# A change to a kernel

A Trainium2 kernel in Tile for eight cores. Each change is traced through the code before it is run; then its result is given, and at the end why.

## The reference

~~~python
import math
import jax, jax.numpy as jnp
from jax import lax
import numpy as np
D_MODEL = 2048
BATCH = 1
SEQ = 512
DEPTH = 1
CHUNK = 64
LEFT_CHUNKS = 8
BAND = LEFT_CHUNKS + 1
N_HEADS = 16
HEAD_DIM = 64
ATTN_WIDTH = N_HEADS * HEAD_DIM
MAX_REL = 128
POOL_WINDOWS = (2, 4, 8, 16)
N_POOL_GROUPS = len(POOL_WINDOWS)
POOL_WIDTH = D_MODEL // 2
POOL_GROUP = POOL_WIDTH // N_POOL_GROUPS
IN_WIDTH = 3 * ATTN_WIDTH + POOL_WIDTH + 2 * D_MODEL
D_FF = ((8 * D_MODEL + 3 * 256 - 1) // (3 * 256)) * 256
EPS = 1e-6
NEG_INF = -1e30
kernel_name = "hybrid_chunk_attn_pool_gated_block"
def rms_norm(x, g):
    xf = x.astype(jnp.float32)
    y = xf * lax.rsqrt(jnp.mean(xf * xf, axis=-1, keepdims=True) + EPS)
    return (y * g.astype(jnp.float32)).astype(x.dtype)
def chunked_rel_attention(q, k, v, rel_bias):
    B, S, _ = q.shape
    nc = S // CHUNK
    qc = q.reshape(B, nc, CHUNK, N_HEADS, HEAD_DIM)
    pad = ((0, 0), (LEFT_CHUNKS * CHUNK, 0), (0, 0))
    kp = jnp.pad(k, pad).reshape(B, nc + LEFT_CHUNKS, CHUNK, N_HEADS, HEAD_DIM)
    vp = jnp.pad(v, pad).reshape(B, nc + LEFT_CHUNKS, CHUNK, N_HEADS, HEAD_DIM)
    band_idx = jnp.arange(nc)[:, None] + jnp.arange(BAND)[None, :]
    kb = kp[:, band_idx].reshape(B, nc, BAND * CHUNK, N_HEADS, HEAD_DIM)
    vb = vp[:, band_idx].reshape(B, nc, BAND * CHUNK, N_HEADS, HEAD_DIM)
    scale = 1.0 / math.sqrt(HEAD_DIM)
    s = jnp.einsum('bnihd,bnjhd->bhnij', qc, kb).astype(jnp.float32) * scale
    i = jnp.arange(CHUNK)
    j = jnp.arange(BAND * CHUNK)
    dist = LEFT_CHUNKS * CHUNK + i[:, None] - j[None, :]
    rel_idx = jnp.clip(dist, -MAX_REL, MAX_REL) + MAX_REL
    bias = rel_bias.astype(jnp.float32)[:, rel_idx]
    key_pos = (jnp.arange(nc)[:, None] - LEFT_CHUNKS) * CHUNK + j[None, :]
    valid = key_pos >= 0
    s = s + bias[None, :, None]
    s = jnp.where(valid[None, None, :, None, :], s, NEG_INF)
    p = jax.nn.softmax(s, axis=-1).astype(v.dtype)
    o = jnp.einsum('bhnij,bnjhd->bnihd', p, vb)
    return o.reshape(B, S, ATTN_WIDTH)
def multiscale_pool(u, pool_w, pool_scale):
    B, S, _ = u.shape
    uf = u.astype(jnp.float32)
    cs = jnp.concatenate([jnp.zeros((B, 1, POOL_WIDTH), jnp.float32),
                          jnp.cumsum(uf, axis=1)], axis=1)
    t = jnp.arange(S)
    outs = []
    for g, w in enumerate(POOL_WINDOWS):
        sl = slice(g * POOL_GROUP, (g + 1) * POOL_GROUP)
        lo = jnp.maximum(t + 1 - w, 0)
        cnt = (t + 1 - lo).astype(jnp.float32)[None, :, None]
        mean = (cs[:, 1:, sl] - cs[:, lo, sl]) / cnt
        outs.append(mean - uf[..., sl])
    d = jnp.stack(outs, axis=2).astype(u.dtype)
    y = jnp.einsum('bsgc,gce->bsge', d, pool_w).reshape(B, S, POOL_WIDTH)
    return y * pool_scale
def swiglu(h, w_gate_up, w_down):
    gu = h @ w_gate_up
    gate, up = gu[..., :D_FF], gu[..., D_FF:]
    return (jax.nn.silu(gate) * up) @ w_down
def setup_float32(seed: int = 0) -> dict:
    key = jax.random.key(0)
    ks = jax.random.split(key, 16)
    f32 = jnp.float32
    def nrm(k, shape, fan_in):
        return jax.random.normal(k, shape, f32) * (fan_in ** -0.5)
    def gain(k, shape):
        return 1.0 + 0.02 * jax.random.normal(k, shape, f32)
    return {
        "x": jax.random.normal(ks[0], (BATCH, SEQ, D_MODEL), f32),
        "norm_mix": gain(ks[1], (DEPTH, D_MODEL)),
        "w_in": nrm(ks[2], (DEPTH, D_MODEL, IN_WIDTH), D_MODEL),
        "rel_bias": 0.1 * jax.random.normal(ks[3], (DEPTH, N_HEADS, 2 * MAX_REL + 1), f32),
        "pool_w": nrm(ks[4], (DEPTH, N_POOL_GROUPS, POOL_GROUP, POOL_GROUP), POOL_GROUP),
        "pool_scale": gain(ks[5], (DEPTH, POOL_WIDTH)),
        "w_branch_a": nrm(ks[6], (DEPTH, ATTN_WIDTH, D_MODEL), ATTN_WIDTH),
        "w_branch_b": nrm(ks[7], (DEPTH, POOL_WIDTH, D_MODEL), POOL_WIDTH),
        "w_out": nrm(ks[8], (DEPTH, D_MODEL, D_MODEL), D_MODEL),
        "norm_ffn": gain(ks[9], (DEPTH, D_MODEL)),
        "w_gate_up": nrm(ks[10], (DEPTH, D_MODEL, 2 * D_FF), D_MODEL),
        "w_down": nrm(ks[11], (DEPTH, D_FF, D_MODEL), D_FF),
        "norm_final": gain(ks[12], (D_MODEL,)),
    }
def reference_float32(x, norm_mix, w_in, rel_bias, pool_w, pool_scale, w_branch_a, w_branch_b,
              w_out, norm_ffn, w_gate_up, w_down, norm_final):
    a0 = 3 * ATTN_WIDTH
    a1 = a0 + POOL_WIDTH
    a2 = a1 + D_MODEL
    for l in range(DEPTH):
        h = rms_norm(x, norm_mix[l])
        z = h @ w_in[l]
        q = z[..., :ATTN_WIDTH]
        k = z[..., ATTN_WIDTH:2 * ATTN_WIDTH]
        v = z[..., 2 * ATTN_WIDTH:a0]
        u = z[..., a0:a1]
        gate_a = jax.nn.sigmoid(z[..., a1:a2])
        gate_b = jax.nn.sigmoid(z[..., a2:])
        y_a = chunked_rel_attention(q, k, v, rel_bias[l])
        y_b = multiscale_pool(u, pool_w[l], pool_scale[l])
        merged = gate_a * (y_a @ w_branch_a[l]) + gate_b * (y_b @ w_branch_b[l])
        x = x + merged @ w_out[l]
        x = x + swiglu(rms_norm(x, norm_ffn[l]), w_gate_up[l], w_down[l])
    return rms_norm(x, norm_final)
_drawn_inputs = setup_float32
def setup_float32(seed=0):
    import zlib
    import numpy as np
    out = dict(_drawn_inputs(seed))
    spreads = {}
    factors = {'norm_mix': 5.199,
     'rel_bias': 8.0,
     'pool_scale': 5.705,
     'norm_ffn': 14.193,
     'norm_final': 8.448}
    for name, (base, spread) in spreads.items():
        noise = np.random.default_rng([zlib.crc32(name.encode()), seed]).standard_normal(out[name].shape)
        drawn = base * np.exp(spread * noise) if base else spread * noise
        out[name] = __import__('jax').numpy.asarray(drawn.astype(out[name].dtype))
    for name, factor in factors.items():
        out[name] = (out[name] * factor).astype(out[name].dtype)
    return out
def setup_inputs():
    return {k: jnp.asarray(v).astype(jnp.bfloat16) for k, v in setup_float32(0).items()}
def reference(**inputs):
    out = reference_float32(**{k: v.astype(jnp.float32) for k, v in inputs.items()})
    return jax.tree.map(lambda v: v.astype(jnp.bfloat16), out)
~~~

## The kernel

This version passes the check below. Lines that stand in the diff are not repeated here, as marked.

~~~python
import math
from contextlib import ExitStack
import ml_dtypes
import numpy as np
import concourse.bass as bass
import concourse.tile as tile
# ... lines 7 to 12 stand in the diff
ALL = ("core_a", "core_b", "hbm")
GROUPS = [list(range(8))]
D = 2048
S = 512
FF = 5632
FFC = 704
EPS = 1e-6
def input_shard_spec():
    return {
        "w_branch_a": (None, None, ALL),
        "w_branch_b": (None, None, ALL),
        "w_out": (None, None, ALL),
# ... lines 25 to 32 stand in the diff
            n = min(t + 1, w)
            for s in range(max(0, t + 1 - w), t + 1):
                band[g, s, 0, t] += 1.0 / n
                band[g, s, 1, t] += 1.0 / w
            band[g, t, 0, t] -= 1.0
# ... lines 38 to 49 stand in the diff
    out = outs[0][0]
    pid = nc.partition_id(engines=[mybir.EngineType.SP])
    es = ExitStack()
    with es:
        cp = es.enter_context(tc.sbuf_pool(name="cp", bufs=1))
        wp = es.enter_context(tc.sbuf_pool(name="wp", bufs=1))
        rp = es.enter_context(tc.sbuf_pool(name="rp", bufs=1))
        sp = es.enter_context(tc.sbuf_pool(name="sp", bufs=2))
        ps = es.enter_context(tc.psum_pool(name="ps", bufs=1))
        def mm_ps(nm="mm"):
# ... lines 60 to 69 stand in the diff
        nc.gpsimd.affine_select(out=ident, in_=ident, compare_op=ALU.is_equal, fill=0.0, base=0, pattern=[[-1, 128]],
                                channel_multiplier=1)
        wa = wp.tile([128, 8, 256], BF, name="wa")
# ... lines 73 to 79 stand in the diff
        mpay = [rp.tile([128, 512], BF, name=f"mpay{h}") for h in range(2)]
        xpay = [rp.tile([128, 516], BF, name=f"xpay{h}") for h in range(2)]
        Rb = cp.tile([128, 512], F32, name="Rb")
        R2b = cp.tile([128, 512], F32, name="R2b")
        rcol = cp.tile([128, 4], F32, name="rcol")
        tg = cp.tile([128, 2, 4, 256], BF, name="tg")
        x1 = [cp.tile([128, 2, 256], BF, name=f"x1_{h}") for h in range(2)]
        aT = [cp.tile([128, 6, 256], BF, name=f"aT{h}") for h in range(2)]
        gv = cp.tile([16, 128], BF, name="gv")
        gv2 = cp.tile([10, 128], BF, name="gv2")
        gT = cp.tile([128, 26], F32, name="gT")
        gfin = cp.tile([128, 256], BF, name="gfin")
# ... lines 92 to 97 stand in the diff
        s1p = s1.enter_context(tc.sbuf_pool(name="s1p", bufs=1))
        xT = s1p.tile([128, 16, 512], BF, name="xT")
        win = s1p.tile([128, 16, 1024], BF, name="win")
        qk = s1p.tile([128, 2, 512], BF, name="qk")
        vu = s1p.tile([128, 4, 256], BF, name="vu")
# ... lines 103 to 109 stand in the diff
        xr = [s1p.tile([128, 2048], BF, name=f"xr{t}", tag="xr", bufs=2) for t in range(4)]
        wb = s1p.tile([128, 8, 256], BF, name="wb")
        dp = es.enter_context(tc.tile_pool(name="dp", bufs=1, space=bass.MemoryType.DRAM))
        rbd = dp.tile([2, 512], BF, name="rbd")
        ld = nc.sync.dma_start
        lda = nc.scalar.dma_start
        def wcols(k0, n, ks=slice(0, 16)):
            return w_in[128 * ks.start:128 * ks.stop, bass.ds(pid * n + k0, n)].rearrange("(k p) n -> p k n", p=128)
        def loads_a():
            lda(out=gv[:], in_=ins["norm_mix"][0].rearrange("(k p) -> k p", p=128))
            for c in (0, 1024):
                ld(out=xr[0][:, c:c + 1024], in_=x[0:128, c:c + 1024])
            ld(out=xr[1][:], in_=x[128:256, :])
            ld(out=rbx[:, 0:257], in_=rb[bass.ds(pid * 2, 2), :])
            for k in range(0, 16, 4):
                ld(out=win[:, k:k + 4, 512:768], in_=wcols(4096, 256, slice(k, k + 4)))
            for k in range(0, 16, 8):
                ld(out=win[:, k:k + 8, 768:1024], in_=wcols(6144, 256, slice(k, k + 8)))
        def loads_b():
            nc.vector.tensor_copy(rfar[:], rbx[:, 256:257])
            nc.vector.tensor_scalar(rbx[:, 0:257], rbx[:, 0:257], rfar[:], 8.0, op0=ALU.subtract, op1=ALU.mult)
# ... lines 131 to 146 stand in the diff
            ld(out=gv2[0:8, :], in_=ins["pool_scale"][0].rearrange("(k p) -> k p", p=128))
            ld(out=gv2[8:10, :], in_=ins["norm_ffn"][0, bass.ds(pid * 256, 256)].rearrange("(k p) -> k p", p=128))
            ld(out=wb[:], in_=ins["w_branch_b"][0].rearrange("(k p) n -> p k n", p=128))
            ld(out=wa[:], in_=ins["w_branch_a"][0].rearrange("(k p) n -> p k n", p=128))
        wguv = ins["w_gate_up"][0]
        def load_gu(pieces):
            for c0, f0, w, k0, k1 in pieces:
                nc.gpsimd.memset(wgu[0:1, k0:k0 + 1, c0:c0 + 1], 0.0)
            for c0, f0, w, k0, k1 in pieces:
                ld(out=wgu[:, k0:k1, c0:c0 + w],
                   in_=wguv[k0 * 128:k1 * 128, bass.ds(pid * FFC + f0, w)].rearrange("(k p) n -> p k n", p=128))
        GA = [(0, 0, 704, k, k + 4) for k in range(0, 16, 4)]
        UP = [(768, FF, 640, k, k + 4) for k in range(0, 16, 4)]
        UL = [(704, FF + 640, 64, 0, 16)]
        mm = nc.tensor.matmul
        def rstd(dst, ss):
            nc.vector.tensor_scalar(dst, ss, 1.0 / D, EPS, op0=ALU.mult, op1=ALU.add)
            nc.gpsimd.tensor_tensor(dst, dst, mhalf[:, 0:dst.shape[-1]], ALU.pow)
        def rows_rep(cols):
            rxs = []
            for c in cols:
                hi = sp.tile([128, 128], BF, name="rxh", bufs=4)
                lo = sp.tile([128, 128], BF, name="rxl", bufs=4)
                nc.vector.tensor_copy(hi[:], c.to_broadcast([128, 128]))
                nc.vector.tensor_tensor(lo[:], c.to_broadcast([128, 128]), hi[:], ALU.subtract)
                rxs.append((hi, lo))
            return rxs
        def rows_bcast(dst, rxs):
            p = mm_ps("rbc")
            for i, (hi, lo) in enumerate(rxs):
                for n, rx in enumerate((hi, lo)):
                    mm(p[:, 128 * i:128 * (i + 1)], lhsT=rx[:], rhs=ident, start=(n == 0), stop=(n == 1))
            nc.vector.tensor_copy(dst, p[:, 0:256])
        def bc3(ap2, n):
            return ap2.unsqueeze(1).to_broadcast([128, n, ap2.shape[-1]])
        def warmup():
            p = mm_ps("warm")
            for _ in range(7):
                mm(p[:], lhsT=warm[:, 0:128], rhs=warm[:], start=True, stop=True)
        def gains(c0, gv):
            n = gv.shape[0]
            p = tr_ps("gtr")
            nc.tensor.transpose(p[:, 0:n], gv[:], ident[0:n, 0:n])
            nc.vector.tensor_copy(gT[:, c0:c0 + n], p[:, 0:n])
        def xpose(t, b):
            p = ps.tile([128, 1024], BF, tag="mm", bufs=6, name="xtr")
            for j in range(8):
                k = 8 * b + j
                nc.tensor.transpose(p[:, 128 * j:128 * (j + 1)], xr[t][:, 128 * k:128 * (k + 1)], ident)
            return p
        def xpose_dve(p, t, b, j):
            k = 8 * b + j
            g = gmix[:, k:k + 4].unsqueeze(2).to_broadcast([128, 4, 128])
            nc.vector.tensor_tensor(xT[:, k:k + 4, 128 * t:128 * (t + 1)],
                                    p[:, 128 * j:128 * j + 512].rearrange("p (k t) -> p k t", k=4), g, ALU.mult)
        def xpose_act(p, t, b):
            for j in range(8):
                k = 8 * b + j
                nc.scalar.activation(xT[:, k, 128 * t:128 * (t + 1)], p[:, 128 * j:128 * j + 128], ACT.Copy,
                                     scale=gmix[:, k:k + 1])
        def xstat(t):
            ss = sp.tile([128, 1], F32, name="ss")
            if t == 3:
                s2 = sp.tile([128, 2], F32, name="ss3", bufs=1)
                for i in range(2):
                    xv = xr[t][:, 1024 * i:1024 * i + 1024]
                    nc.vector.scalar_tensor_tensor(aT[i][:, 0:4, :].rearrange("p j t -> p (j t)"), xv, 1.0, xv,
                                                   op0=ALU.mult, op1=ALU.mult, accum_out=s2[:, i:i + 1])
                nc.vector.tensor_tensor(ss[:], s2[:, 0:1], s2[:, 1:2], ALU.add)
            else:
                nc.scalar.activation(sqj, xr[t][:], ACT.Square, accum_out=ss[:])
            rstd(rcol[:, t:t + 1], ss[:])
        def rb_half(hf):
            rows_bcast(Rb[:, 256 * hf:256 * hf + 256], rows_rep([rcol[:, 2 * hf + i:2 * hf + i + 1] for i in range(2)]))
        def proj(p, hf, c0, m, ks=range(16)):
            tk = slice(256 * hf, 256 * hf + 256)
            for k in ks:
                mm(p[:, 256 * m:256 * m + 256], lhsT=win[:, k, c0 + 128 * m:c0 + 128 * m + 128], rhs=xT[:, k, tk],
# ... lines 225 to 236 stand in the diff
            for k in range(16):
                c0 = 512 + 256 * ab + 128 * m
                mm(p[:, 0:256], lhsT=win[:, k, c0:c0 + 128], rhs=xT[:, k, tk], start=(k == 0), stop=(k == 15))
            return p
        def gate_evac(p, hf, ab, m):
            z = sp.tile([128, 256], F32, name="zg0", tag="zf")
            nc.vector.tensor_tensor(z[:], p[:, 0:256], Rb[:, 256 * hf:256 * hf + 256], ALU.mult)
            nc.scalar.activation(tg[:, hf, 2 * ab + m, :], z[:], ACT.Tanh, scale=0.5)
        Ps, PTs = {}, {}
        def scores(t):
            P = Ps[t] = s1p.tile([128, 2, 512], BF, name="P", bufs=2)
            nk = 128 * (t + 1)
            sps = []
            for h in range(2):
                s = mm_ps("sp")
                sps.append(s)
                hp = slice(64 * h, 64 * h + 64)
                mm(s[:, 0:nk], lhsT=qk[hp, 0, 128 * t:128 * t + 128], rhs=qk[hp, 1, 0:nk], start=True, stop=False)
            for h in range(2):
                s = sps[h]
                if t >= 1:
                    mm(s[:, nk - 256:nk - 128], lhsT=han[:, h, 1, :], rhs=anti, start=False, stop=False)
                mm(s[:, nk - 128:nk], lhsT=han[:, h, 0, :], rhs=anti, start=False, stop=True)
                mx = sp.tile([128, 1], F32, name="mx")
                nc.vector.tensor_reduce(mx[:], s[:, 0:nk], AX.X, ALU.max)
                nb = sp.tile([128, 1], F32, name="nb")
                nc.vector.tensor_scalar(nb[:], mx[:], -0.125, None, op0=ALU.mult)
                sm = sp.tile([128, 1], F32, name="sm")
                nc.scalar.activation(P[:, h, 0:nk], s[:, 0:nk], ACT.Exp, bias=nb[:], scale=0.125, accum_out=sm[:])
                rs = sp.tile([128, 1], F32, name="rs")
                nc.vector.reciprocal(rs[:], sm[:])
                nc.vector.tensor_scalar(P[:, h, 0:nk], P[:, h, 0:nk], rs[:], None, op0=ALU.mult)
        def ptrans(t):
            P = Ps[t]
            nk = 128 * (t + 1)
            pt = tr_ps("ptr")
            for h in range(2):
                for j in range(t + 1):
                    nc.tensor.transpose(pt[:, 512 * h + 128 * j:512 * h + 128 * j + 128], P[:, h, 128 * j:128 * j + 128], ident)
            PT = PTs[t] = s1p.tile([128, 2, 512], BF, name="PT", bufs=2)
            nc.vector.tensor_copy(PT[:, :, 0:nk], pt[:].rearrange("p (h k) -> p h k", h=2)[:, :, 0:nk])
        def pv(yp, t):
            PT = PTs[t]
            c0 = 128 * (t % 2)
            for h in range(2):
                for j in range(t + 1):
                    mm(yp[64 * h:64 * h + 64, c0:c0 + 128], lhsT=vu[:, j, 64 * h:64 * h + 64],
                       rhs=PT[:, h, 128 * j:128 * j + 128], start=(j == 0), stop=(j == t))
            mm(yp[:, 256 + c0:256 + c0 + 128], lhsT=vu[:, t, 128:256], rhs=band[:, 0 if t == 0 else 1, :],
               start=True, stop=(t == 0))
            if t >= 1:
                mm(yp[:, 256 + c0:256 + c0 + 128], lhsT=vu[:, t - 1, 128:256], rhs=band[:, 2, :], start=False, stop=True)
        def y_evac(yp, hf):
            nc.scalar.activation(ypay[hf][:], yp[:], ACT.Copy)
# ... lines 291 to 299 stand in the diff
            for a in range(2):
                for e in range(2):
                    mm(p[:, 256 * a:256 * a + 256], lhsT=pwT[:, e, 256 * g + 128 * a:256 * g + 128 * a + 128],
                       rhs=wb[:, 2 * g + e, :], start=(e == 0), stop=(e == 1))
            nc.scalar.activation(wc[:, 2 * g:2 * g + 2, :], p[:].rearrange("p (a n) -> p a n", a=2), ACT.Copy)
        def merge(hf):
            for m in range(2):
                pa, pb = mm_ps("pa"), mm_ps("pb")
                for k in range(8):
                    mm(pa[:, 0:256], lhsT=wa[:, k, 128 * m:128 * m + 128], rhs=yall[hf][:, k, 0:256], start=(k == 0), stop=(k == 7))
                for k in range(8):
                    mm(pb[:, 0:256], lhsT=wc[:, k, 128 * m:128 * m + 128], rhs=yall[hf][:, k, 256:512], start=(k == 0), stop=(k == 7))
                t1 = sp.tile([128, 256], F32, name="t1", tag="zf")
                t2 = sp.tile([128, 256], F32, name="t2", tag="zf")
                nc.vector.scalar_tensor_tensor(t1[:], tg[:, hf, m, :], 1.0, pa[:, 0:256], op0=ALU.add, op1=ALU.mult)
                nc.vector.scalar_tensor_tensor(t2[:], tg[:, hf, 2 + m, :], 1.0, pb[:, 0:256], op0=ALU.add, op1=ALU.mult)
                nc.vector.tensor_tensor(mpay[hf][:, 256 * m:256 * m + 256], t1[:], t2[:], ALU.add)
        def wout(hf):
# ... lines 318 to 344 stand in the diff
        def ffn_bcast(hf, r2):
            rows_bcast(R2b[:, 256 * hf:256 * hf + 256], r2)
        def gu_mm(hf, p, c, c0):
            for k in range(16):
                mm(p[:, c:c + 256], lhsT=wgu[:, k, c0:c0 + 128], rhs=xall[hf][:, k // 2, 256 * (k % 2):256 * (k % 2) + 256],
                   start=(k == 0), stop=(k == 15))
        def gu_last_mm(hf):
            p = mm_ps("gup")
            gu_mm(hf, p, 0, 640)
            return p
        def gu_last_evac(hf, p):
            tk = slice(256 * hf, 256 * hf + 256)
            z = sp.tile([128, 256], F32, name="zf5", tag="zf")
            nc.vector.tensor_tensor(z[:], p[:, 0:256], R2b[:, tk], ALU.mult)
            s = sp.tile([128, 256], F32, name="sf5", tag="sf")
            nc.scalar.activation(s[64:128, :], z[0:64, :], ACT.Silu)
            nc.vector.tensor_tensor(aT[hf][64:128, 5, :], s[64:128, :], z[64:128, :], ALU.mult)
        def gu_part(hf, j, p, gu):
            gu_mm(hf, p, 256 * gu, gu * 768 + 128 * j)
        def gu_tile_mm(hf, j):
            p = mm_ps("gup")
            for gu in range(2):
                gu_part(hf, j, p, gu)
            return p
        def gu_tile_evac(hf, j, p):
            tk = slice(256 * hf, 256 * hf + 256)
            z = sp.tile([128, 2, 256], F32, name="zf")
            nc.vector.tensor_tensor(z[:], p[:].rearrange("p (m t) -> p m t", m=2), bc3(R2b[:, tk], 2), ALU.mult)
            s = sp.tile([128, 256], F32, name="sf")
            nc.scalar.activation(s[:], z[:, 0, :], ACT.Silu)
            nc.vector.tensor_tensor(aT[hf][:, j, :], s[:], z[:, 1, :], ALU.mult)
        def gu_tile(hf, j):
            gu_tile_evac(hf, j, gu_tile_mm(hf, j))
        MAN = {mybir.EngineType.PE, mybir.EngineType.Pool, mybir.EngineType.Activation, mybir.EngineType.SP}
        with tc.manual_schedule(engines=MAN | {mybir.EngineType.DVE}):
            nc.scalar.activation(mpay[0][:, 0:1], warm[:, 0:1], ACT.Copy)
            loads_a()
            warmup()
            gains(0, gv)
            px = {}
            for t in range(2):
                for b in range(2):
                    px[t, b] = xpose(t, b)
            for j in (0, 4):
                for t in range(2):
                    xpose_dve(px[t, 0], t, 0, j)
            for t in range(2):
                xpose_act(px[t, 1], t, 1)
            loads_b()
            xstat(0)
            xstat(1)
# ... lines 396 to 404 stand in the diff
            rb_half(0)
            for ab in range(2):
                for m in range(2):
                    gate_evac(gp[ab][m], 0, ab, m)
            for h in range(2):
                nc.vector.memset(han[0:64, h, 0, 0:64], -1e30)
            p = mm_ps("qkp")
# ... lines 412 to 434 stand in the diff
                y_evac(yp, 0)
# ... lines 436 to 442 stand in the diff
                gains(16, gv2)
                fold_scale()
                vu_mm(2)
# ... lines 446 to 461 stand in the diff
                yp = mm_ps("yp")
                pv(yp, 2)
# ... lines 464 to 488 stand in the diff
                for j in range(2):
                    gu_part(0, j, pg[j], 0)
                ffn_bcast(0, r2)
                gu_last_evac(0, pl)
                sq = wout(1)
                gu_part(0, 0, pg[0], 1)
                gu_tile_evac(0, 0, pg[0])
                x_stats(1, sq)
                bcast(5, xall[1][:], xpay[1][:], xall[1][:])
                nc.gpsimd.memset(wdn[0:1, 0:41:8, 0:1], 0.0)
                nc.gpsimd.memset(wdn[64:65, 40:41, 0:1], 0.0)
                wdv = ins["w_down"][0]
                wd5 = wdv.rearrange("(c r) n -> r c n", c=8)
                for j in range(5):
                    ld(out=wdn[:, 8 * j:8 * j + 8, :], in_=wd5[128 * j:128 * j + 128, :, :])
                for e in range(2):
                    ld(out=wdn[64 * e:64 * e + 64, 40:44, :], in_=wd5[640:704, e::2, :])
                gu_part(0, 1, pg[1], 1)
                gu_tile_evac(0, 1, pg[1])
        def down_mm(t, c0, w):
            hf, i = t // 2, t % 2
            p = mm_ps("dn")
            tk = slice(128 * i, 128 * i + 128)
            for j in range(6):
                for c in range(8 if j < 5 else 4):
                    if j < 5:
                        lt = actall[hf][:, c, 256 * j + 128 * i:256 * j + 128 * i + 128]
                    else:
                        lt = hx[hf][:, 2 * c, tk]
                    mm(p[:, 0:w], lhsT=lt, rhs=wdn[:, 8 * j + c, c0:c0 + w], start=(j == 0 and c == 0), stop=(j == 5 and c == 3))
                if j == 0:
# ... lines 520 to 536 stand in the diff
                return cc.remote_dma_broadcast_einops(actall[hf][:, :, 512 * i:min(512 * i + 512, 1280)],
                                                      aT[hf][:, 2 * i:min(2 * i + 2, 5), :].rearrange("p j t -> p (j t)"),
                                                      remote_sem=cc.sems[hf], repeat="R p f -> S p R f")
            def send_last(hf):
                inc = cc.remote_dma_broadcast_einops(hx[hf][0:64, :, :], aT[hf][64:128, 5, :], remote_sem=cc.sems[2 + hf],
                                                     repeat="R p f -> S p R f")
# ... lines 543 to 564 stand in the diff
                for j in (2, 3):
                    gu_tile(0, j)
                r2 = ffn_rows(1)
                inc += send_act(0, 1)
                gu_tile(0, 4)
                inc += send_act(0, 2)
                cc.wait_inc(cc.sems[0], inc, acquire=[actall[0][:]])
                pl = gu_last_mm(1)
                ffn_bcast(1, r2)
                gu_last_evac(1, pl)
                send_last(1)
                inc = 0
                for i in range(3):
                    for j in range(2 * i, min(2 * i + 2, 5)):
                        gu_tile(1, j)
                    inc += send_act(1, i)
                cc.wait_inc(cc.sems[1], inc, acquire=[actall[1][:]])
            with tc.manual_schedule(engines={mybir.EngineType.PE, mybir.EngineType.Pool, mybir.EngineType.DVE,
# ... lines 583 to 601 stand in the diff
~~~

## The check

Each version is built for the chip and then run in the instruction-level simulator with its race detector on. The run must end, and the outputs must be finite and agree with the reference within bounds. A version can fail by a data race, a semaphore race, a deadlock, NaN or inf, wrong values, a read of memory that it has not written, or a refusal by the build. The simulator fills memory that was never written with NaN and refuses most reads of bytes that still belong to an earlier tile. Tile gives a tile its slot at its first write; tiles of one tag take their slots in the order in which the code first writes them, while other ready work may be reordered; a deadlock over slots is found when the kernel is built.

## Change 1, to the kernel above

~~~diff
--- before.py
+++ after.py
@@ -7,6 +7,7 @@
 from concourse import mybir
 BF = mybir.dt.bfloat16
 F32 = mybir.dt.float32
+I32 = mybir.dt.int32
 ACT = mybir.ActivationFunctionType
 ALU = mybir.AluOpType
 AX = mybir.AxisListType
@@ -25,8 +26,6 @@
         "w_down": (None, None, ALL),
     }
 def _consts():
-    ident = np.eye(128)
-    cb = np.concatenate([np.fliplr(ident), 2.0 * ident, np.ones((128, 2))], axis=1).astype(ml_dtypes.bfloat16)
     band = np.zeros((4, 128, 3, 128), np.float32)
     for g, w in enumerate((2, 4, 8, 16)):
         for t in range(128):
@@ -38,12 +37,10 @@
             band[g, t, 1, t] -= 1.0
             for s in range(t + 1 - w, 0):
                 band[g, 128 + s, 2, t] += 1.0 / w
-    return cb, band.reshape(4 * 128, 384).astype(ml_dtypes.bfloat16)
+    return band.reshape(4 * 128, 384).astype(ml_dtypes.bfloat16)
 def kernel(tc, ins, outs):
     nc = tc.nc
-    cb_np, band_np = _consts()
-    cb_d = nc.inline_tensor(cb_np, name="c_bf")
-    band_d = nc.inline_tensor(band_np, name="c_band")
+    band_d = nc.inline_tensor(_consts(), name="c_band")
     x = ins["x"][0]
     w_in = ins["w_in"][0]
     rb = ins["rel_bias"][0]
@@ -60,10 +57,10 @@
             return ps.tile([128, 512], F32, tag="mm", bufs=6, name=nm)
         def tr_ps(nm="tr"):
             return ps.tile([128, 1024], BF, tag="tr", bufs=2, name=nm)
-        cb = cp.tile([128, 258], BF, name="cb")
-        anti = cb[:, 0:128]
-        ident2 = cb[:, 128:256]
-        ones = cb[:, 256:257]
+        anti_t = cp.tile([128, 128], BF, name="anti")
+        anti = anti_t[:]
+        ones_t = cp.tile([128, 2], BF, name="ones")
+        ones = ones_t[:, 0:1]
         ident_t = cp.tile([128, 128], BF, name="ident")
         ident = ident_t[:]
         nc.gpsimd.memset(ident, 1.0)
@@ -73,7 +70,7 @@
         wc = wp.tile([128, 8, 256], BF, name="wc")
         wo = wp.tile([128, 16, 256], BF, name="wo")
         wgu = wp.tile([128, 16, 2 * FFC], BF, name="wgu")
-        mall = [rp.tile([128, 8, 516], BF, name=f"mall{h}") for h in range(2)]
+        mall = [rp.tile([128, 8, 520], BF, name=f"mall{h}") for h in range(2)]
         xall = [rp.tile([128, 8, 516], BF, name=f"xall{h}") for h in range(2)]
         yall = xall
         ypay = [rp.tile([128, 512], BF, name=f"ypay{h}") for h in range(2)]
@@ -92,6 +89,10 @@
         gmix, psc, gffn = gT[:, 0:16], gT[:, 16:24], gT[:, 24:26]
         mhalf = cp.tile([128, 2], F32, name="mhalf")
         nc.gpsimd.memset(mhalf[:], -0.5)
+        nc.gpsimd.memset(anti, 1.0)
+        nc.gpsimd.affine_select(out=anti, in_=anti, compare_op=ALU.is_equal, fill=0.0, base=-127, pattern=[[1, 128]],
+                                channel_multiplier=1)
+        nc.gpsimd.memset(ones_t[:], 1.0)
         warm = cp.tile([128, 512], BF, name="warm")
         nc.vector.memset(warm[:], 1.0)
         s1 = es.enter_context(ExitStack())
@@ -103,7 +104,7 @@
         han = s1p.tile([128, 2, 2, 128], BF, name="han")
         band = s1p.tile([128, 3, 128], BF, name="band")
         pwT = s1p.tile([128, 2, 1024], BF, name="pwT")
-        xo = cp.tile([128, 4, 256], BF, name="xo")
+        xo = cp.tile([128, 2, 512], BF, name="xo")
         rbx = ypay[1][0:2, :]
         rfar = s1p.tile([2, 1], F32, name="rfar")
         sqj = wc[:].rearrange("p k n -> p (k n)")
@@ -131,16 +132,17 @@
             nc.vector.memset(rbx[:, 257:512], 0.0)
             ld(out=rbd[:], in_=rbx)
             ld(out=win[:, :, 0:128], in_=wcols(0, 128))
-            ld(out=cb[:], in_=cb_d[:, :])
             src = rbd[0:1, 1:129]
             for h in range(2):
                 ld(out=han[:, h], in_=bass.AP(tensor=src.tensor, offset=src.offset + 512 * h, ap=[[1, 128], [128, 2], [1, 128]]))
             for k in range(0, 16, 8):
                 ld(out=win[:, k:k + 8, 128:256], in_=wcols(1024, 128, slice(k, k + 8)))
-            nc.sync.dma_start_transpose(out=xT[:, :, 256:512], in_=x[256:512, :])
+            for b in range(2):
+                nc.sync.dma_start_transpose(out=xT[:, 8 * b:8 * b + 8, 256:512], in_=x[256:512, 1024 * b:1024 * b + 1024])
             for n, c0 in enumerate((2048, 3072)):
                 ld(out=win[:, :, 256 + n * 128:384 + n * 128], in_=wcols(c0, 128))
             nc.sync.dma_start_transpose(out=pwT[:], in_=ins["pool_w"][0].rearrange("g c e -> (g c) e"))
+            nc.sync.dma_start_transpose(out=xo[:], in_=x[:, bass.ds(pid * 256, 256)])
             ld(out=band[:], in_=band_d[bass.ds((pid // 2) * 128, 128), :].rearrange("p (a t) -> p a t", a=3))
             ld(out=xr[2][:], in_=x[256:384, :])
             ld(out=xr[3][:], in_=x[384:512, :])
@@ -225,12 +227,18 @@
                    start=(k == 0), stop=(k == 15))
         def qk_evac(p, hf):
             tk = slice(256 * hf, 256 * hf + 256)
+            if hf == 1:
+                for m in range(2):
+                    nc.vector.tensor_tensor(qk[:, m, tk], p[m][:, 0:256], Rb[:, tk], ALU.mult)
+                return
             nc.vector.tensor_tensor(qk[:, :, tk], p[:].rearrange("p (m t) -> p m t", m=2), bc3(Rb[:, tk], 2), ALU.mult)
-        def vu_mm(t):
-            p = mm_ps("vup")
-            for k in range(16):
+        def vu_mm(t, ks=range(16), p=None):
+            p = p or mm_ps("vup")
+            for k in ks:
                 mm(p[:, 0:256], lhsT=xT[:, k, 128 * t:128 * t + 128], rhs=win[:, k, 256:512], start=(k == 0), stop=(k == 15))
-            nc.scalar.activation(vu[:, t, :], p[:, 0:256], ACT.Copy, scale=rcol[:, t:t + 1])
+            if ks[-1] == 15:
+                nc.scalar.activation(vu[:, t, :], p[:, 0:256], ACT.Copy, scale=rcol[:, t:t + 1])
+            return p
         def gate_mm(hf, ab, m):
             p = mm_ps("gp")
             tk = slice(256 * hf, 256 * hf + 256)
@@ -291,9 +299,9 @@
         def fold_scale():
             for k in range(8):
                 nc.vector.tensor_scalar(wb[:, k, :], wb[:, k, :], psc[:, k:k + 1], None, op0=ALU.mult)
-        def gain_half(hf):
+        def gain_half(hf, b):
             tk = slice(256 * hf, 256 * hf + 256)
-            for k in range(16):
+            for k in range(8 * b, 8 * b + 8):
                 nc.vector.tensor_scalar(xT[:, k, tk], xT[:, k, tk], gmix[:, k:k + 1], None, op0=ALU.mult)
         def fold_mm(g):
             p = mm_ps("wcp")
@@ -318,27 +326,24 @@
             sq = sp.tile([128, 2, 256], BF, name="sq1", bufs=1)
             for m in range(2):
                 p = mm_ps("op")
-                c = slice(256 * m, 256 * m + 256)
                 for k in range(16):
                     mm(p[:, 0:256], lhsT=wo[:, k, 128 * m:128 * m + 128],
-                       rhs=mall[hf][:, k // 2, 256 * (k % 2):256 * (k % 2) + 256], start=(k == 0), stop=False)
-                for i in range(2):
-                    mm(p[:, 128 * i:128 * i + 128], lhsT=xo[:, 2 * hf + i, 128 * m:128 * m + 128], rhs=ident2,
-                       start=False, stop=(i == 1))
-                nc.scalar.activation(sq[:, m, :], p[:, 0:256], ACT.Square, scale=0.5)
-                nc.vector.tensor_scalar(xpay[hf][:, c], p[:, 0:256], 0.5, gffn[:, m:m + 1], op0=ALU.mult, op1=ALU.mult)
-                nc.vector.tensor_scalar(x1[hf][:, m, :], p[:, 0:256], 0.5, None, op0=ALU.mult)
+                       rhs=mall[hf][:, k // 2, 256 * (k % 2):256 * (k % 2) + 256], start=(k == 0), stop=(k == 15))
+                z = sp.tile([128, 256], F32, name="zx", tag="zf")
+                nc.vector.scalar_tensor_tensor(z[:], p[:, 0:256], 0.5, xo[:, m, 256 * hf:256 * hf + 256], op0=ALU.mult, op1=ALU.add)
+                nc.scalar.activation(sq[:, m, :], z[:], ACT.Square)
+                nc.vector.tensor_scalar(xpay[hf][:, 256 * m:256 * m + 256], z[:], gffn[:, m:m + 1], None, op0=ALU.mult)
+                nc.vector.tensor_copy(x1[hf][:, m, :], z[:])
             return sq
         def x_stats(hf, sq):
             p = mm_ps("ssp")
             for i in range(2):
                 for m in range(2):
                     mm(p[:, i:i + 1], lhsT=sq[:, m, 128 * i:128 * i + 128], rhs=ones, start=(m == 0), stop=(m == 1))
-            nc.vector.tensor_copy(xpay[hf][:, 512:514], p[:, 0:2])
-            nc.vector.tensor_tensor(xpay[hf][:, 514:516], p[:, 0:2], xpay[hf][:, 512:514], ALU.subtract)
+            nc.vector.tensor_copy(xpay[hf][:, 512:516].bitcast(F32), p[:, 0:2])
         def ffn_rows(hf):
             ss = sp.tile([128, 2], F32, name="ss2")
-            nc.vector.tensor_reduce(ss[:], xall[hf][:, :, 512:516].rearrange("p r (l t) -> p t r l", l=2), AX.XY, ALU.add)
+            nc.vector.tensor_reduce(ss[:], xall[hf][:, :, 512:516].bitcast(F32).rearrange("p r t -> p t r"), AX.X, ALU.add)
             r2 = sp.tile([128, 2], F32, name="r2")
             rstd(r2[:], ss[:])
             return rows_rep([r2[:, i:i + 1] for i in range(2)])
@@ -396,9 +401,10 @@
             gp = []
             for ab in range(2):
                 pp = [mm_ps("gp") for m in range(2)]
-                for k in (0, 8):
+                ks = 4 if ab == 0 else 8
+                for k in range(0, 16, ks):
                     for m in range(2):
-                        for kk in range(k, k + 8):
+                        for kk in range(k, k + ks):
                             c0 = 512 + 256 * ab + 128 * m
                             mm(pp[m][:, 0:256], lhsT=win[:, kk, c0:c0 + 128], rhs=xT[:, kk, 0:256], start=(kk == 0), stop=(kk == 15))
                 gp.append(pp)
@@ -412,23 +418,27 @@
             for m in range(2):
                 proj(p, 0, 0, m)
             qk_evac(p, 0)
-            gain_half(1)
-            scores(0)
-            scores(1)
-            pqk = mm_ps("qkp")
-            for m in range(2):
-                proj(pqk, 1, 0, m)
+            pqk = [mm_ps("qkp") for m in range(2)]
+            for b in range(2):
+                gain_half(1, b)
+                for k in range(8 * b, 8 * b + 8):
+                    for m in range(2):
+                        mm(pqk[m][:, 0:256], lhsT=win[:, k, 128 * m:128 * m + 128], rhs=xT[:, k, 256:512], start=(k == 0), stop=(k == 15))
+                if b == 0:
+                    scores(0)
+                    scores(1)
         with tc.collective(replica_groups=GROUPS, sems=6,
                            shared_outs=[b[:] for b in (*mall, *xall)]) as cc:
             def bcast(i, dst, src, whole):
-                inc = cc.remote_dma_broadcast_einops(dst, src, remote_sem=cc.sems[i], repeat="R p f -> S p R f")
+                inc = cc.remote_dma_broadcast_einops(dst.bitcast(I32), src.bitcast(I32), remote_sem=cc.sems[i], repeat="R p f -> S p R f")
                 cc.wait_inc(cc.sems[i], inc, acquire=[whole])
             with tc.manual_schedule(engines=MAN):
-                pg10 = gate_mm(1, 0, 0)
+                pg = [gate_mm(1, 0, m) for m in range(2)]
                 vu_mm(0)
                 ptrans(0)
+                vu1 = vu_mm(1, range(8))
                 ptrans(1)
-                vu_mm(1)
+                vu_mm(1, range(8, 16), vu1)
                 yp = mm_ps("yp")
                 pv(yp, 0)
                 pv(yp, 1)
@@ -436,7 +446,6 @@
                 bcast(0, yall[0][:, :, 0:512], ypay[0][:], yall[0][:])
                 nc.gpsimd.memset(wo[0:1, 0:1, 0:1], 0.0)
                 ld(out=wo[:], in_=ins["w_out"][0].rearrange("(k p) n -> p k n", p=128))
-                ld(out=xo[:], in_=x[:, bass.ds(pid * 256, 256)].rearrange("(t p) n -> p t n", p=128))
                 load_gu(UL + GA[:1])
                 xstat(2)
                 xstat(3)
@@ -446,16 +455,15 @@
                 vu_mm(3)
                 rb_half(1)
                 qk_evac(pqk, 1)
-                gate_evac(pg10, 1, 0, 0)
+                for m in range(2):
+                    gate_evac(pg[m], 1, 0, m)
+                scores(2)
                 for g in range(4):
                     fold_mm(g)
-                scores(2)
+                scores(3)
                 merge(0)
                 bcast(2, mall[0][:, :, 0:512], mpay[0][:], mall[0][:])
                 load_gu(GA[1:3])
-                scores(3)
-                p = gate_mm(1, 0, 1)
-                gate_evac(p, 1, 0, 1)
                 ptrans(2)
                 p = gate_mm(1, 1, 0)
                 ptrans(3)
@@ -464,25 +472,26 @@
                 pv(yp, 3)
                 y_evac(yp, 1)
                 bcast(1, yall[1][:, :, 0:512], ypay[1][:], yall[1][:])
-                load_gu(GA[3:] + UP[:1])
+                load_gu(GA[3:])
                 gate_evac(p, 1, 1, 0)
                 sq = wout(0)
                 p = gate_mm(1, 1, 1)
                 x_stats(0, sq)
                 bcast(4, xall[0][:], xpay[0][:], xall[0][:])
-                load_gu(UP[1:2])
+                load_gu(UP[:1])
                 gate_evac(p, 1, 1, 1)
                 merge(1)
                 bcast(3, mall[1][:, :, 0:512], mpay[1][:], mall[1][:])
-                load_gu(UP[2:])
+                load_gu(UP[1:])
                 ld(out=gfin[:], in_=ins["norm_final"][bass.ds(pid * 256, 256)].unsqueeze(0).to_broadcast([128, 256]))
                 s1.close()
                 s2p = es.enter_context(tc.sbuf_pool(name="s2p", bufs=1, reuse_waits="tile"))
                 wdn = s2p.tile([128, 44, 256], BF, name="wdn")
                 actall = [s2p.tile([128, 8, 1280], BF, name=f"actall{h}") for h in range(2)]
                 hx = [s2p.tile([128, 8, 256], BF, name=f"hx{h}") for h in range(2)]
-                xfp = [s2p.tile([128, 258], BF, name=f"xfp{t}") for t in range(4)]
-                xf = [mall[t // 2][:, :, 258 * (t % 2):258 * (t % 2) + 258] for t in range(4)]
+                xfp = [s2p.tile([128, 260], BF, name=f"xfp{t}") for t in range(4)]
+                xw = [258, 258, 258, 260]
+                xf = [mall[t // 2][:, :, 258 * (t % 2):258 * (t % 2) + xw[t]] for t in range(4)]
                 r2 = ffn_rows(0)
                 pl = gu_last_mm(0)
                 pg = [mm_ps("gup") for j in range(2)]
@@ -520,17 +529,15 @@
                     for m in range(w // 128):
                         mm(p[:, 128 * m:128 * m + 128], lhsT=x1[hf][:, c0 // 128 + m, tk], rhs=ident, start=False, stop=False)
             return p
-        def down_evac(t, p, c0, w):
-            ss = sp.tile([128, 1], F32, name="ssf", bufs=3)
+        def down_evac(t, p, c0, w, s, eps):
+            ss = xfp[t][:, s:s + 2].bitcast(F32)
             x2 = s2p.tile([128, 256], F32, name="x2", bufs=2)
             sj = s2p.tile([128, 256], BF, name="sqf", bufs=2)
             nc.vector.tensor_copy(x2[:, 0:w], p[:, 0:w])
-            nc.vector.scalar_tensor_tensor(sj[:, 0:w], x2[:, 0:w], 1.0 / D, x2[:, 0:w], op0=ALU.mult, op1=ALU.mult, accum_out=ss[:])
+            nc.vector.scalar_tensor_tensor(sj[:, 0:w], x2[:, 0:w], 1.0 / D, x2[:, 0:w], op0=ALU.mult, op1=ALU.mult, accum_out=ss)
             (nc.gpsimd if t == 3 else nc.vector).tensor_tensor(xfp[t][:, c0:c0 + w], x2[:, 0:w], gfin[:, c0:c0 + w], ALU.mult)
-            return ss
-        def down_stats(t, ss, more):
-            nc.vector.tensor_scalar(xfp[t][:, 256:257], ss[:], more, None, op0=ALU.add)
-            nc.vector.scalar_tensor_tensor(xfp[t][:, 257:258], ss[:], more, xfp[t][:, 256:257], op0=ALU.add, op1=ALU.subtract)
+            if eps:
+                nc.vector.tensor_scalar(ss, ss, EPS / 8, None, op0=ALU.add)
         with tc.collective(replica_groups=GROUPS, sems=8,
                            shared_outs=[b[:] for b in (*actall, *hx, *mall)]) as cc:
             def send_act(hf, i):
@@ -543,22 +550,24 @@
                 cc.wait_inc(cc.sems[2 + hf], inc, acquire=[hx[hf][:]])
                 ld(out=hx[hf][64:128, 0::2, :], in_=hx[hf][0:64, 1::2, :])
             def send(t, c0, c1, acc=0):
-                inc = cc.remote_dma_broadcast_einops(xf[t][:, :, c0:c1], xfp[t][:, c0:c1], remote_sem=cc.sems[4 + t],
+                inc = cc.remote_dma_broadcast_einops(xf[t][:, :, c0:c1].bitcast(I32), xfp[t][:, c0:c1].bitcast(I32), remote_sem=cc.sems[4 + t],
                                                      repeat="R p f -> S p R f")
-                if c1 == 258:
+                if c1 == xw[t]:
                     cc.wait_inc(cc.sems[4 + t], inc + acc, acquire=[xf[t]])
                 return inc
             def token_scale(t):
                 r = sp.tile([128, 1], F32, name="rf")
-                nc.vector.tensor_reduce(r[:], xf[t][:, :, 256:258], AX.XY, ALU.add)
+                nc.vector.tensor_reduce(r[:], xf[t][:, :, 256:xw[t]].bitcast(F32), AX.XY, ALU.add)
                 nc.gpsimd.tensor_tensor(r[:], r[:], mhalf[:, 0:1], ALU.pow)
                 return r
             def store(t, r):
                 o = xall[t % 2][:].rearrange("p r n -> p (r n)")[:, 2048 * (t // 2):2048 * (t // 2) + 2048]
-                for h in range(2):
-                    oh = o[:, 1024 * h:1024 * h + 1024]
-                    nc.vector.tensor_scalar(oh.rearrange("p (r n) -> p r n", r=4), xf[t][:, 4 * h:4 * h + 4, 0:256], r[:], None, op0=ALU.mult)
-                    (nc.sync if h == 0 else nc.scalar).dma_start(out=out[128 * t:128 * t + 128, 1024 * h:1024 * h + 1024], in_=oh)
+                r0 = 0
+                for i, n in enumerate((1, 2, 2, 3) if t == 3 else (4, 4)):
+                    oh = o[:, 256 * r0:256 * (r0 + n)]
+                    nc.vector.tensor_scalar(oh.rearrange("p (r n) -> p r n", r=n), xf[t][:, r0:r0 + n, 0:256], r[:], None, op0=ALU.mult)
+                    (nc.sync, nc.scalar)[i % 2].dma_start(out=out[128 * t:128 * t + 128, 256 * r0:256 * (r0 + n)], in_=oh)
+                    r0 += n
             with tc.manual_schedule(engines=MAN):
                 send_last(0)
                 inc = send_act(0, 0)
@@ -583,19 +592,16 @@
                                              mybir.EngineType.Activation}):
                 for t in range(3):
                     p = down_mm(t, 0, 256)
-                    ss = down_evac(t, p, 0, 256)
-                    down_stats(t, ss, EPS / 8)
+                    down_evac(t, p, 0, 256, 256, True)
                     send(t, 0, 258)
                     if t < 2:
                         store(t, token_scale(t))
                 p = down_mm(3, 0, 128)
-                ssa = down_evac(3, p, 0, 128)
-                nc.vector.tensor_scalar(ssa[:], ssa[:], EPS / 8, None, op0=ALU.add)
+                down_evac(3, p, 0, 128, 256, True)
                 inc = send(3, 0, 128)
                 r2 = token_scale(2)
                 p = down_mm(3, 128, 128)
-                ssb = down_evac(3, p, 128, 128)
-                down_stats(3, ssb, ssa[:])
-                send(3, 128, 258, inc)
+                down_evac(3, p, 128, 128, 258, False)
+                send(3, 128, 260, inc)
                 store(2, r2)
                 store(3, token_scale(3))
~~~

### Trace

1. Hunks in order.
- `I32` is added. `_consts` loses `cb`, and `anti_t` [128,128] and `ones_t` [128,2], built on Pool, replace `cb`.
- `mall` rows grow 516→520.
- `xo` becomes [128,2,512], filled by a transposing DMA in `loads_b`. The `xT` transpose splits in two.
- `qk_evac` takes two PSUM tiles for half 1, `vu_mm` may run in halves, and `gain_half` works per eight k.
- `wout` adds x on the Vector engine through `zx` (tag `zf`) instead of on PE.
- `x_stats`/`ffn_rows` carry fp32 sums in columns 512:516. The broadcasts in `bcast` and `send` use int32 views.
- The early order of gates, scores and loads changes (tag `mm`, 6 bufs; `P`, 2 bufs).
- `xfp` is 260 wide, and `down_evac` writes fp32 sums into it. `store` splits tile 3 into 1,2,2,3.

2. Constants. `base=-127, pattern=[[1, 128]], channel_multiplier=1` gives p+i−127. It is zero at p=0,i=127, at p=64,i=63 and at p=127,i=0, so the kept ones form the flipped identity that `np.fliplr(ident)` gave. `nc.gpsimd.memset(anti, 1.0)` writes every byte first. `ones = ones_t[:, 0:1]` follows a full memset. `ident2` was read only in the removed `wout` matmuls, and no remaining line names `cb`. Space: `cb` at 516 bytes gives way to 260, `mall` adds 2·8·4·2=128 and `xfp` 16; growth is negligible.

3. Does `xo` hold the right elements? The source `x[:, bass.ds(pid * 256, 256)]` is [512,256], and the out is [128,2,512]. The `pwT` transpose has the same form: [1024,256] into [128,2,1024]. So xo[p,m,t]=x[t,256·pid+128m+p]. `wout` reads `xo[:, m, 256 * hf:256 * hf + 256]`, matching the token order of `mall[hf]`. Type is 2-byte, the destination is SBUF, and rows are a multiple of 16, which meets the Trainium skill's limits on the DMA page. Whether a register offset is accepted in a transposing source the skill does not say; `pid` lives on SP, the issuing engine. All four transposes are on `nc.sync`, one stream, so the crossbar corruption between two streams does not arise. Against remote sends, Tile serializes transposes.

4. The split `xT` load: b=0 writes k 0..7 from columns 0:1024, b=1 writes k 8..15 from 1024:2048. Together they cover the old range. `gain_half(1, 0)` scales k 0..7 before the matmuls of k 0..7, `gain_half(1, 1)` k 8..15. Each k is scaled once, and `vu_mm(2)` and `gate_mm(1, ...)` come later in code.

5. PSUM slots, first region. The four `gp` tiles plus `rbc` make five, and `gate_evac` releases four. `qkp` is next and is released by `qk_evac(p, 0)`. Then two `pqk`, two `sp` for t=0 and two for t=1: six live at most, once `qkp` is free. Could the Vector order block that? It is manual: `qk_evac`, `gain_half(1,0)`, score work, `gain_half(1,1)`. PE needs from it only earlier items at each point, so no cycle forms. Each tile is a full 2 KiB bank, so the two open `pqk` groups cannot clear each other's written bits, nor can `sp`.

6. PSUM, second region. Held: `pqk` 2 and `pg` 2. `vu_mm(0)` takes a fifth, `vu1` a sixth, and `yp` waits for the evacuation of `vup` by ACT, already issued. `vu_mm(2)`, `vu_mm(3)` and `rbc` use the two slots left; `rb_half(1)` is evacuated by Vector without needing `pqk` free. Then `qk_evac(pqk, 1)` and the two `gate_evac` release four. `scores(2)`, `fold_mm`, `scores(3)` and `merge(0)` follow with six available. No slot waits on a later instruction of its own queue.

7. `vu_mm` halves: `range(8)` ends at 7, so no activation and the group stays open; `range(8, 16)` starts with k=8, start False, stops at 15, then evacuates. `p = p or mm_ps("vup")` relies on a tile being truthy; the lines show no length or boolean method. `P`: scores(2) and scores(3) reuse the buffers of P0 and P1, whose readers `ptrans(0)` and `ptrans(1)` were issued before. `PT` for 2 and 3 follows `pv(yp, 0)` and `pv(yp, 1)`.

8. `wout` arithmetic. Before: 0.5·(p+2x). Now `z = 0.5·p + xo`, the same. It has one PSUM input and one SBUF input, legal on the Vector engine. `zx` shares tag `zf` with two buffers; m=0's readers (Square, two Vector ops) precede any third `zf` tile. Around `wout(1)` the order zf5, zx, zx, zf has every reader issued before its buffer is needed again, so this is closed.

9. fp32 in bf16 rows. `xpay[hf][:, 512:516].bitcast(F32)` starts at byte 1024 and gives [128,2], matching `p[:, 0:2]`. In `ffn_rows`, [128,8,4] bf16 becomes [128,8,2] fp32, rearranged to [128,2,8]; reduce over X gives [128,2]. Int32 views: `xall` rows 516→258 words, `mall` rows 520→260 words. Copies move bits unchanged, so no conversion occurs. `mall[..0:512]` and `yall[..0:512]` are 256 words, even on both sides.

10. Final sums. t=0..2: `ss` is `xfp[t][:, 256:258]` as one fp32 at byte 512; `accum_out=ss`, then EPS/8 added, then `send(t, 0, 258)`, 129 words. `xf[1]` begins at element 258, byte 516, word 129: aligned. t=3: first half writes the sum at 256 with EPS/8, second at 258 (byte 516) without. `send(3, 128, 260, inc)` carries both. `xf[3]` covers 258:518 of 520, and `xf[2]` 0:258, disjoint. `token_scale(3)` reduces 8·2 values: one EPS in total. `if c1 == xw[t]` fires for 258,258,258,260 and for tile 3 adds `acc`, so the semaphore target counts both sends.

11. Could the first send of tile 3 race with later writes to `xfp[3]`? It reads 0:128; later writes are 128:256 and 258:260. The sum at 256 is already finished in Vector code before it, and the second send reads it. No overlap.

12. `store(3)`: r0=0,1,3,5 with n=1,2,2,3 ends at 8; columns 0:256, 256:768, 768:1280, 1280:2048. These lie in `xall[1]` from 2048 to 4096 of 4128, apart from `store(1)`. `load_gu` covers GA[:1], GA[1:3], GA[3:], UP[:1], UP[1:], UL: complete.

13. Remote overwrite: `bcast(4)` replaces peers' `yall[0]` only after `wout(0)`, which needs `mall[0]` from every peer, sent after that peer's `merge(0)`. The same holds for half 1 through `mall[1]`.

14. Weighing: no fault was followed to a failure. The riskiest new access is the transposing load of `xo` with a per-core offset, whose layout is closed by the read `xo[:, m, 256 * hf:256 * hf + 256]`; a builder refusal of that offset or of an int32 view remains the residual risk. The forecast is that the version will pass.

Verdict before the run: it passes the check (chance of passing: 84 in 100).

### Result

The version passed the check.

## Why change 1 passed

A near version produced NaN or inf:

~~~text
concourse.bass_interp.WorkerFailure: Worker process crashed during simulation: 2 (exit code 1), 4 (exit code 1), 5 (exit code 1), 7 (exit code 1)
Worker 2 raised bass_rust.NonfiniteError: xpay0_129 has 3 nan elements, 0.004542151162790698%
(The other workers' errors are in this exception's `raised`, and on stderr.)
~~~

From that version to this one:

~~~diff
--- before.py
+++ after.py
@@ -8,4 +8,5 @@
 BF = mybir.dt.bfloat16
 F32 = mybir.dt.float32
+I32 = mybir.dt.int32
 ACT = mybir.ActivationFunctionType
 ALU = mybir.AluOpType
@@ -430,5 +431,5 @@
                            shared_outs=[b[:] for b in (*mall, *xall)]) as cc:
             def bcast(i, dst, src, whole):
-                inc = cc.remote_dma_broadcast_einops(dst, src, remote_sem=cc.sems[i], repeat="R p f -> S p R f")
+                inc = cc.remote_dma_broadcast_einops(dst.bitcast(I32), src.bitcast(I32), remote_sem=cc.sems[i], repeat="R p f -> S p R f")
                 cc.wait_inc(cc.sems[i], inc, acquire=[whole])
             with tc.manual_schedule(engines=MAN):
@@ -550,5 +551,5 @@
                 ld(out=hx[hf][64:128, 0::2, :], in_=hx[hf][0:64, 1::2, :])
             def send(t, c0, c1, acc=0):
-                inc = cc.remote_dma_broadcast_einops(xf[t][:, :, c0:c1], xfp[t][:, c0:c1], remote_sem=cc.sems[4 + t],
+                inc = cc.remote_dma_broadcast_einops(xf[t][:, :, c0:c1].bitcast(I32), xfp[t][:, c0:c1].bitcast(I32), remote_sem=cc.sems[4 + t],
                                                      repeat="R p f -> S p R f")
                 if c1 == xw[t]:
~~~

The change stores fp32 sums inside bf16 payloads: `nc.vector.tensor_copy(xpay[hf][:, 512:516].bitcast(F32), p[:, 0:2])`. Each sum then occupies two bf16 elements. The upper half is a sensible number, but the lower half is raw mantissa bits and can have all eight bf16 exponent bits set, which reads as NaN or inf.

The line that keeps this right is in `bcast`: `dst.bitcast(I32), src.bitcast(I32)`. The bytes move as integers and are read back as fp32 by `ffn_rows`.

The near version sent the same buffer as bf16. Its message, `xpay0_129 has 3 nan elements, 0.004542151162790698%`, matches that payload: 128·516 = 66,048 elements, and 3 of them is that percentage. Workers 2, 4, 5 and 7 crashed, which fits a data-dependent bit pattern; the message gives no columns, but a NaN in columns 0:512 would reach `gu_mm` in the passing version too, whose outputs are finite, so the three lie in columns 512:516. The deciding rule, that the simulator tests a transfer's elements in the dtype of its view, comes from the message and the differing lines.

`send` has the same hazard with the sum in `xfp[t]` and the same cast; that failure alone was not run. The uncast version was not run on a chip; a plain copy keeping dtype should preserve the bits.

The trace in hindsight. The forecast was right. Step 9 came nearest: it traced the fp32 sums into bf16 columns, their word counts and the int32 views, and noted that "Copies move bits unchanged". It did not ask how the payload would look as bf16, so the NaN hazard that the casts remove went unnamed. The pass settles for the builder and simulator the doubts of steps 3 and 14 over the register offset in the transposing load and the int32 views, and that of step 7, `p = p or mm_ps("vup")`, which rested on a guess about a tile's truth value. Nothing here was shown on a chip.

To carry over. When fp32 values are packed into a bf16 buffer, check the dtype view of every later transfer of that buffer: a transfer viewed as bf16 can show NaN in the low halves, while an integer view carries the same bytes without that test failing.
